# A change to a kernel

A Trainium2 kernel in Tile. Each change is traced through the code before it is run; then its result is given, and at the end why.

## The inputs

From the reference program:

~~~python
D_MODEL = 1024
BATCH = 1
SEQ = 1024
DEPTH = 1
N_MIXERS = 2
MLSTM_HEADS = 4
MLSTM_DQK = D_MODEL // (2 * MLSTM_HEADS)
MLSTM_DV = D_MODEL // MLSTM_HEADS
MLSTM_QK = MLSTM_HEADS * MLSTM_DQK
MLSTM_V = MLSTM_HEADS * MLSTM_DV
MLSTM_IN = 2 * MLSTM_QK + 2 * MLSTM_V + 2 * MLSTM_HEADS
CHUNK = 64
SCONV_WIDTH = D_MODEL
CONV_K = 3
D_FF = 2816
EPS = 1e-6
kernel_name = "xlstm_shortconv_convffn_hybrid"
_drawn_inputs = setup_inputs
def setup_inputs(seed: int = 0) -> dict:
    key = jax.random.key(seed)
    ks = jax.random.split(key, 24)
    f32 = jnp.float32
    def nrm(k, shape, scale):
        return jax.random.normal(k, shape, f32) * scale
    def gain(k, shape):
        return 1.0 + 0.02 * jax.random.normal(k, shape, f32)
    b_i = 0.1 * jax.random.normal(ks[3], (MLSTM_HEADS,), f32)
    b_f = 3.0 + 0.5 * jax.random.normal(ks[4], (MLSTM_HEADS,), f32)
    return {
        "x": jax.random.normal(ks[0], (BATCH, SEQ, D_MODEL), f32),
        "l0_norm_mix": gain(ks[1], (D_MODEL,)),
        "l0_mlstm_w_in": nrm(ks[2], (D_MODEL, MLSTM_IN), D_MODEL ** -0.5),
        "l0_mlstm_b_gates": jnp.concatenate([b_i, b_f]),
        "l0_mlstm_head_norm": gain(ks[5], (MLSTM_HEADS, MLSTM_DV)),
        "l0_mlstm_w_out": nrm(ks[6], (MLSTM_V, D_MODEL), MLSTM_V ** -0.5),
        "l0_norm_ffn": gain(ks[7], (D_MODEL,)),
        "l0_ffn_w_up": nrm(ks[8], (D_MODEL, 2 * D_FF), D_MODEL ** -0.5),
        "l0_ffn_conv_w": nrm(ks[9], (CONV_K, 2 * D_FF), CONV_K ** -0.5),
        "l0_ffn_conv_b": nrm(ks[10], (2 * D_FF,), 0.02),
        "l0_ffn_w_down": nrm(ks[11], (D_FF, D_MODEL), D_FF ** -0.5),
        "l1_norm_mix": gain(ks[12], (D_MODEL,)),
        "l1_sconv_w_in": nrm(ks[13], (D_MODEL, 3 * SCONV_WIDTH), D_MODEL ** -0.5),
        "l1_sconv_conv_w": nrm(ks[14], (CONV_K, SCONV_WIDTH), CONV_K ** -0.5),
        "l1_sconv_conv_b": nrm(ks[15], (SCONV_WIDTH,), 0.02),
        "l1_sconv_w_out": nrm(ks[16], (SCONV_WIDTH, D_MODEL), SCONV_WIDTH ** -0.5),
        "l1_norm_ffn": gain(ks[17], (D_MODEL,)),
        "l1_ffn_w_up": nrm(ks[18], (D_MODEL, 2 * D_FF), D_MODEL ** -0.5),
        "l1_ffn_conv_w": nrm(ks[19], (CONV_K, 2 * D_FF), CONV_K ** -0.5),
        "l1_ffn_conv_b": nrm(ks[20], (2 * D_FF,), 0.02),
        "l1_ffn_w_down": nrm(ks[21], (D_FF, D_MODEL), D_FF ** -0.5),
        "final_norm": gain(ks[22], (D_MODEL,)),
    }
def setup_inputs(seed=0):
    import zlib
    import numpy as np
    out = dict(_drawn_inputs(seed))
    spreads = {}
    factors = {'l0_mlstm_head_norm': 5.104,
     'l0_norm_ffn': 4.199,
     'l0_ffn_conv_b': 4.31,
     'final_norm': 2.818}
    for name, (base, spread) in spreads.items():
        noise = np.random.default_rng([zlib.crc32(name.encode()), seed]).standard_normal(out[name].shape)
        drawn = base * np.exp(spread * noise) if base else spread * noise
        out[name] = __import__('jax').numpy.asarray(drawn.astype(out[name].dtype))
    for name, factor in factors.items():
        out[name] = (out[name] * factor).astype(out[name].dtype)
    return out
~~~

## The kernel

This version passes the check below. Parts that the changes do not touch are left out, as marked.

~~~python
from contextlib import ExitStack, nullcontext
import concourse.bass as bass
import concourse.tile as tile
from concourse import mybir
from concourse.masks import make_identity
from concourse._compat import with_exitstack
F32 = mybir.dt.float32
F32R = mybir.dt.float32r
BF16 = mybir.dt.bfloat16
AF = mybir.ActivationFunctionType
ALU = mybir.AluOpType
PSUM = bass.MemoryType.PSUM
DRAM = bass.MemoryType.DRAM
P = 128
T = 1024
D = 1024
H = 4
DQK = 128
DV = 256
QK = 512
VW = 1024
DFF = 2816
EPS = 1e-6
NT = T // P
NK = D // P
NF = DFF // P
C_K = QK
C_V = 2 * QK
C_O = C_V + VW
C_G = C_O + VW
X_FLIP = 4
HS_LAG = 5
HS_AHEAD = 2
def bcast(ap, n=P):
    return bass.AP(ap.tensor, ap.offset, [[0, n]] + [list(d) for d in ap.ap])
# ... lines 36 to 52 left out
):
# ... lines 54 to 58 left out
    w_up_v = w_up.rearrange("(a p k) n -> p a k n", a=2, p=P)
    w_down_v = w_down.rearrange("(k p) n -> p k n", p=P)
    const = ctx.enter_context(tc.tile_pool(name="const", bufs=1))
    small = ctx.enter_context(tc.tile_pool(name="small", bufs=2))
    big = ctx.enter_context(tc.tile_pool(name="big", bufs=6))
    rawp = ctx.enter_context(tc.tile_pool(name="rawp", bufs=3))
    wp = ctx.enter_context(tc.tile_pool(name="wp", bufs=5))
    a4 = ctx.enter_context(tc.tile_pool(name="a4", bufs=4))
    gp = ctx.enter_context(tc.tile_pool(name="gp", bufs=1))
    dram = ctx.enter_context(tc.tile_pool(name="dram", bufs=1, space=DRAM))
    d2_cm = tc.tile_pool(name="d2", bufs=17)
    d2 = d2_cm.__enter__()
    ident = const.tile([P, P], F32, name="ident")
    make_identity(nc, ident)
    one = const.tile([1, P], F32, name="one")
    nc.vector.memset(one, 1.0)
    mhalf = const.tile([P, 2], F32, name="mhalf")
    nc.vector.memset(mhalf, -0.5)
    maskub = const.tile([P, P], F32, name="maskub")
# ... lines 78 to 81 left out
    )
    def after(i):
        return tc.issue_after(i.ins) if i is not None else nullcontext()
    full = slice(None)
    dma_mark = [None]
    dma_last = [None]
    def split(src_aps, shape, behind=None, raw=None):
        if raw is None:
            raw = rawp.tile([P, 1056], F32, name="raw", tag="raw")
        hi = wp.tile([P, 1056], F32R, name="whi", tag="wh")
        lo = wp.tile([P, 1056], F32R, name="wlo", tag="wl")
        n = shape[0] * shape[1]
        view = lambda t: t[:, :n].rearrange("p (a b) -> p a b", b=shape[1])
        rv, hv, lv = view(raw), view(hi), view(lo)
# ... lines 96 to 104 left out
        return hv, lv
    def mm3(ps, a, b, first, last, chain=False):
        nc.tensor.matmul(ps, a[0], b[1], start=first, stop=False, skip_group_check=chain)
        nc.tensor.matmul(ps, a[0], b[0], start=False, stop=False, skip_group_check=chain)
        return nc.tensor.matmul(ps, a[1], b[0], start=False, stop=last, skip_group_check=chain)
    def rstd_of(ss, n, width, name):
        r = small.tile([P, n], F32, name=name)
        nc.gpsimd.tensor_scalar(
            out=r, in0=ss, scalar1=1.0 / width, scalar2=EPS, op0=ALU.mult, op1=ALU.add
        )
        nc.gpsimd.tensor_tensor(r, r, mhalf[:, :n], op=ALU.pow)
        return r
    def transposed(src, dst, cols, kbase, nblk, pool, tag, bufs, step=1):
        ps = pool.tile([P, 512], F32, name="tp", tag=tag, bufs=bufs)
        for i in range(nblk):
            blk = src[:, i * P:(i + 1) * P] if step == 1 else src.rearrange("t (p k) -> t k p", k=step)[:, i]
            nc.tensor.transpose(ps[:, i * P:(i + 1) * P], blk, ident)
        psv = ps.rearrange("p (a b) -> p a b", b=P)
        hd = dst[0][:, kbase:kbase + nblk, cols]
        ih = nc.scalar.copy(hd, psv)
        return ih, nc.vector.tensor_sub(dst[1][:, kbase:kbase + nblk, cols], psv, hd.bitcast(F32))
    def flip_out(a, src, buf):
        nc.sync.dma_start(
            out=bass.AP(buf.tensor, buf.offset + a * P, [[2 * P, P], [2 * P * P, 4], [1, P]]), in_=src
        )
    def flip_in(buf, dst, cols_, r, f, behind=(None, None)):
        nc.sync.dma_start(out=r, in_=buf)
        with after(behind[1]):
            nc.vector.transpose(
                f.rearrange("p (k j b) -> p b k j", k=NK, b=4),
                r.rearrange("p (b a i k) -> p (b a) k i", b=4, a=2, k=4),
            )
        fv = f.rearrange("p (k t) -> p k t", k=NK)
        hd = dst[0][:, :, cols_]
        with after(behind[0]):
            nc.scalar.copy(hd, fv)
        return nc.vector.tensor_sub(dst[1][:, :, cols_], fv, hd.bitcast(F32))
    def big_pair(name):
        return (
            big.tile([P, NK, 512], F32R, name=name + "h", tag="t16"),
            big.tile([P, NK, 512], F32R, name=name + "l", tag="t16"),
        )
    psa_cm = tc.tile_pool(name="psa", bufs=2, space=PSUM, reuse_waits="tile")
    psa = psa_cm.__enter__()
    bg = const.tile([P, 2 * H], F32, name="bg")
    sq_mark = [None]
    def rms_scale(halves, name, behind=None):
        junk = const.tile([P, 512], BF16, name="junk", tag="junk")
        ss2 = small.tile([P, 2], F32, name="ss2")
        with after(behind):
            for n in range(2):
                sq = nc.scalar.activation(junk, halves[n], AF.Square, scale=1.0 / 32.0, accum_out=ss2[:, n:n + 1])
        sq_mark[0] = sq
        r = small.tile([P, 1], F32, name=name)
        nc.gpsimd.tensor_scalar(
            out=r, in0=ss2[:, 0:1], scalar1=ss2[:, 1:2], scalar2=EPS, op0=ALU.add, op1=ALU.add
        )
        nc.gpsimd.tensor_tensor(r, r, mhalf[:, :1], op=ALU.pow)
        return r
    def norm_rows(t, xt, behind):
        hv = [xt[:, n * 512:(n + 1) * 512] for n in range(2)]
        r = rms_scale(hv, "rstd1", behind)
        for n in range(2):
            last = nc.vector.scalar_tensor_tensor(
                out=hv[n], in0=hv[n], scalar=r, in1=g_ps[n], op0=ALU.mult, op1=ALU.mult
            )
        return last
    yT = [big_pair("yT0"), big_pair("yT1")]
    def load_x(t):
        xt = a4.tile([P, D], F32, name="xt", tag="a4")
        with after(dma_mark[0]):
            nc.sync.dma_start(out=xt, in_=x2[t * P:(t + 1) * P])
        return xt
    grow = a4.tile([1, D], F32, name="grow", tag="a4")
    nc.sync.dma_start(out=grow, in_=norm_mix.rearrange("(a b) -> a b", a=1))
    x0 = a4.tile([P, D], F32, name="xt", tag="a4")
# ... lines 181 to 183 left out
    warm = psa.tile([P, 512], F32, name="warm", tag="pc", bufs=4)
# ... lines 185 to 187 left out
    with after(wi):
        for n in range(2):
            gt = psa.tile([P, 512], F32, name="g_ps", tag="pc", bufs=4)
            nc.tensor.matmul(gt, one, grow[:, n * 512:(n + 1) * 512], start=True, stop=True)
            g_ps.append(gt)
    gn = const.tile([P, NT, 2 * H], F32, name="gn")
    v_aug = {}
    def v_tile(p, t):
        vt = d2.tile([P, 2, 258], F32, name="vt", tag="d2")
        nc.vector.memset(vt[:, :, 256:258], 1.0)
        v_aug[p, t] = vt
        return vt
    x_d = [dram.tile([P, D], F32, name=f"x_d{t}") for t in range(NT)]
    xf = []
    def prep(t, behind=None):
# ... lines 203 to 205 left out
        if t >= X_FLIP:
            for a in range(2):
                flip_out(a, xt[:, a * 512:(a + 1) * 512], x_d[t][:, :])
            if not xf:
                xf.append(big.tile([P, 4, D], F32, name="xf", tag="t16"))
# ... lines 211 to 215 left out
    def ystat(t, k):
        half, cols = t // 4, slice((t % 4) * P, (t % 4 + 1) * P)
        return yT[half][0][:, k, cols], yT[half][1][:, k, cols]
    def v0(t):
        pa = psa.tile([P, 264], F32, name="pv0", tag="pa")
        pb = psa.tile([P, 256], F32, name="pv1", tag="pb")
        for ps, w in ((pa, wv0[0]), (pb, wv0[1])):
            for k in range(NK):
                mm3(ps, ystat(t, k), (w[k // 4][0][:, k % 4], w[k // 4][1][:, k % 4]), k == 0, k == NK - 1)
        vt = v_tile(0, t)
        nc.vector.tensor_copy(vt[:, 0, :256], pa[:, :256])
        nc.vector.tensor_add(gn[:, t, :], pa[:, 256:264], bg)
        nc.vector.tensor_copy(vt[:, 1, :256], pb)
# ... lines 229 to 238 left out
    raw_b = [big.tile([P, 1024], F32, name=f"raw_b{kq}", tag="t16") for kq in range(2)]
# ... lines 240 to 252 left out
    gate_cm = tc.tile_pool(name="gate", side="right", bufs=1)
    gate = gate_cm.__enter__()
    z = gate.tile([P, NT, H], F32, name="zabs")
    lf = gate.tile([P, NT, H], F32, name="lf")
    li = gate.tile([P, NT, H], F32, name="li")
# ... lines 258 to 262 left out
    R = NT * H
# ... lines 264 to 267 left out
    def v1(t):
        pa = psa.tile([P, 512], F32, name="pv2", tag="pa" if t % 2 else "pb")
        for k in range(NK):
            w = wv1[k // 2]
            mm3(pa, ystat(t, k), (w[0][:, k % 2], w[1][:, k % 2]), k == 0, k == NK - 1)
        vt = v_tile(1, t)
        nc.scalar.copy(vt[:, :, :256], pa.rearrange("p (a b) -> p a b", a=2))
    v1(0)
    gps = psa.tile([P, 512], F32, name="gps", tag="pc", bufs=4)
    nc.tensor.transpose(gps[:R, 0:P], li.rearrange("p a b -> p (a b)"), ident)
    nc.tensor.transpose(gps[:R, P:2 * P], lf.rearrange("p a b -> p (a b)"), ident)
    rows = gate.tile([R, 2, P], F32, name="rows")
    nc.vector.tensor_copy(rows.rearrange("p a b -> p (a b)"), gps[:R, :2 * P])
    ones_r = gate.tile([R, P], F32, name="ones_r")
    nc.vector.memset(ones_r, 1.0)
    ab = gate.tile([R, 3, P], F32, name="ab")
# ... lines 284 to 286 left out
    ends = gate.tile([R, 2], F32, name="ends")
# ... lines 288 to 290 left out
    gps2 = psa.tile([P, 512], F32, name="gps2", tag="pc", bufs=4)
    nc.tensor.transpose(gps2[:1, 0:R], ends[:, 0:1], ident[:R, :R])
    nc.tensor.transpose(gps2[:1, R:2 * R], ends[:, 1:2], ident[:R, :R])
    er = gate.tile([1, 2, H, NT], F32, name="er")
    nc.vector.tensor_copy(er, gps2[:1, :2 * R].rearrange("p (a c h) -> p a h c", a=2, h=H))
    mch = gate.tile([1, H, NT + 1], F32, name="mch")
# ... lines 297 to 301 left out
    mrow = gate.tile([1, NT, H], F32, name="mrow")
    nc.vector.tensor_copy(mrow, mch[:, :, :NT].rearrange("p h c -> p c h"))
    v1(2)
    gps3 = psa.tile([P, 512], F32, name="gps3", tag="pc", bufs=4)
    nc.tensor.matmul(gps3[:R, 0:1], mrow.rearrange("p c h -> p (c h)"), one[:, 0:1], start=True, stop=True)
    mprev = gate.tile([R, 1], F32, name="mprev")
    nc.vector.tensor_copy(mprev, gps3[:R, 0:1])
    mt = gate.tile([R, P], F32, name="mt")
    nc.vector.scalar_tensor_tensor(out=mt, in0=ab[:, 2], scalar=mprev, in1=ab[:, 0], op0=ALU.max, op1=ALU.add)
    bc = gate.tile([R, 2, P], F32, name="bc")
    nc.vector.tensor_sub(bc[:, 0], ab[:, 0], mt)
    nc.scalar.activation(bc[:, 1], bc[:, 0], AF.Exp, bias=mprev)
    ea = gate.tile([R, P], F32, name="ea")
    nc.scalar.activation(ea, mt, AF.Exp, scale=-1.0)
    v1(3)
    gps4 = psa.tile([P, 512], F32, name="gps4", tag="pc", bufs=4)
    nc.tensor.transpose(gps4[:, 0:R], ab[:, 1], ident[:R, :R])
    nc.tensor.transpose(gps4[:, R:2 * R], ea, ident[:R, :R])
    cols = const.tile([P, 2, NT, H], F32, name="cols")
    nc.vector.tensor_copy(cols.rearrange("p a c h -> p (a c h)"), gps4[:, :2 * R])
    scr = [dram.tile([R, P], F32, name=f"scr{i}") for i in range(2)]
    nc.sync.dma_start(out=scr[0], in_=bc[:, 0])
    nc.sync.dma_start(out=scr[1], in_=bc[:, 1])
    def rows_bcast(i, c, h0, nh):
        s = scr[i][c * H + h0:c * H + h0 + nh, :]
        return bass.AP(s.tensor, s.offset, [[0, P], [P, nh], [1, P]])
    decay = {}
    def decay_quad(p, q):
        dt_ = a4.tile([P, 4, 2, P], F32, name="dmat", tag="a4")
        s = scr[0][4 * q * H + 2 * p:4 * q * H + 2 * p + 1, :]
        nc.sync.dma_start(out=dt_, in_=bass.AP(s.tensor, s.offset, [[0, P], [H * P, 4], [1, 2 * P]]))
        for i in range(4):
            for j in range(2):
                nc.vector.scalar_tensor_tensor(
                    out=dt_[:, i, j], in0=dt_[:, i, j], scalar=cols[:, 0, 4 * q + i, 2 * p + j:2 * p + j + 1],
                    in1=maskub, op0=ALU.add, op1=ALU.add,
                )
        dv = dt_.rearrange("p i j t -> p (i j t)")
# ... lines 340 to 342 left out
    cwr = a4.tile([NF * 2, 4, P], F32, name="cwr", tag="a4")
    nc.sync.dma_start(out=cwr[:, :3], in_=conv_w.rearrange("t (m c) -> m t c", c=P))
    nc.sync.dma_start(out=cwr[:, 3], in_=conv_b.rearrange("(m c) -> m c", c=P))
    cwp = psa.tile([P, 4, 2 * NF], F32, name="cwp", tag="pc", bufs=4)
    for i in range(4):
        nc.tensor.transpose(cwp[:, i], cwr[:, i], ident[:2 * NF, :2 * NF])
    cw = const.tile([P, 4, 2 * NF], F32, name="cw")
    nc.vector.tensor_copy(cw, cwp)
# ... lines 351 to 354 left out
    qT = big.tile([P, H, T], F32, name="qT", tag="t16")
    kT = big.tile([P, H, T], F32, name="kT", tag="t16")
    def stat_w(src, col, behind=None):
        cs = slice(col, col + P)
        return split([(slice(4 * a, 4 * a + 4), full, src[:, a, :, cs]) for a in range(2)], (NK, P), behind)
    for h in range(H):
        for isq in (True, False):
            w = stat_w(w_in_v, h * DQK + (0 if isq else C_K))
            ps = [psa.tile([P, 512], F32, name="pqk", tag=tg) for tg in ("pa", "pb")]
            for half in range(2):
                for k in range(NK):
                    mm3(ps[half], (w[0][:, k], w[1][:, k]), (yT[half][0][:, k], yT[half][1][:, k]), k == 0, k == NK - 1)
            for half in range(2):
                sl = slice(half * 512, half * 512 + 512)
                if isq:
                    nc.scalar.mul(qT[:, h, sl], ps[half], float(DQK) ** -0.5)
                else:
                    nc.vector.tensor_copy(kT[:, h, sl], ps[half])
    hn = gp.tile([P, H * DV], F32, name="hn", tag="g")
    with after(dma_mark[0]):
        nc.sync.dma_start(out=hn, in_=bcast(head_norm.rearrange("h d -> (h d)")))
    dma_mark[0] = None
    gate_cm.__exit__(None, None, None)
    mix_cm = tc.tile_pool(name="mix", side="right", bufs=2, reuse_waits="tile")
    mix = mix_cm.__enter__()
    hs_t = {}
    wo = {}
    def o_weights(p):
        wo[p] = [
            split([(full, slice(0, 512), w_in_v[:, kp // 2, kp % 2 * 2:kp % 2 * 2 + 2, C_O + 512 * p:C_O + 512 * p + 512])], (2, 512))
            for kp in range(4)
        ]
    def o_gate(p, c):
        ps = psa.tile([P, 512], F32, name="po", tag="pa")
        for k in range(NK):
            w = wo[p][k // 2]
            mark = mm3(ps, ystat(c, k), (w[0][:, k % 2], w[1][:, k % 2]), k == 0, k == NK - 1)
        hs = d2.tile([P, 516], F32, name="hs", tag="d2")
        nc.scalar.activation(hs[:, :512], ps, AF.Sigmoid)
        nc.gpsimd.tensor_tensor(hs[:, :512], hs[:, :512], hn[:, p * 512:(p + 1) * 512], op=ALU.mult)
        hs_t[p, c] = hs
        return mark
    c32 = mix.tile([P, 2, 258], F32, name="c32", bufs=1)
    state = [None]
    hs_mark = []
    def hi_lo(dst, src):
        nc.scalar.copy(dst[0], src)
        nc.vector.tensor_sub(dst[1], src, dst[0].bitcast(F32))
    def front(p, c):
        cs = slice(c * P, (c + 1) * P)
        h0 = 2 * p
        dm = decay.pop((p, c))
        more = c + 1 < NT
        nsk = 2 if more else 1
        sk = psa.tile([P, 2, 2, P], F32, name="sk", tag="pb")
        for j in range(2):
            nc.tensor.matmul(sk[:, 0, j], kT[:, h0 + j, cs], qT[:, h0 + j, cs], start=True, stop=True)
        if more:
            for j in range(2):
                nc.tensor.transpose(sk[:, 1, j], kT[:, h0 + j, cs], ident)
        dec = qs = None
        v = a4.tile([P, 2, 2, 258], F32R, name="vhl", tag="a4")
# ... lines 417 to 420 left out
        skx = mix.tile([P, 2, 2, 2, P], F32R, name="skx", bufs=1)
        hi_lo((skx[:, 0, :nsk], skx[:, 1, :nsk]), sk[:, :nsk])
        if c:
            scb = mix.tile([P, 2, P], F32, name="scb")
            nc.sync.dma_start(out=scb, in_=rows_bcast(1, c, h0, 2))
            dec = small.tile([P, 2, 1], F32, name="dec")
            nc.vector.tensor_copy(dec, scb[:, :, P - 1:P])
            nc.vector.tensor_mul(scb, qT[:, h0:h0 + 2, cs], scb)
            qs = mix.tile([P, 2, 2, P], F32R, name="qs", bufs=1)
            hi_lo((qs[:, 0], qs[:, 1]), scb)
        return skx, qs, v, dec
    def back(p, c, skx, qs, v, dec):
# ... lines 433 to 435 left out
        if more:
            for j in range(2):
                kv = psa.tile([P, 258], F32, name="kv", tag="pc", bufs=4)
                mm3(kv, (skx[:, 0, 1, j], skx[:, 1, 1, j]), (v[:, 0, j], v[:, 1, j]), True, True)
                if c == 0:
                    nc.vector.tensor_copy(c32[:, j], kv)
                else:
                    nc.vector.scalar_tensor_tensor(
                        out=c32[:, j], in0=c32[:, j], scalar=dec[:, j], in1=kv, op0=ALU.mult, op1=ALU.add
                    )
        den = small.tile([P, 2], F32, name="den")
        nums = []
        for j in range(2):
            num = psa.tile([P, 258], F32, name="num", tag="pc", bufs=4)
            mm3(num, (skx[:, 0, 0, j], skx[:, 1, 0, j]), (v[:, 0, j], v[:, 1, j]), True, c == 0)
            if c:
                mm3(num, (qs[:, 0, j], qs[:, 1, j]), (prev[:, 0, j], prev[:, 1, j]), False, True)
            nums.append(num)
        if more:
            state[0] = mix.tile([P, 2, 2, 258], F32R, name="cst", bufs=1)
            hi_lo((state[0][:, 0], state[0][:, 1]), c32)
        ss = small.tile([P, 2], F32, name="ssh")
        junk = const.tile([P, 512], BF16, name="junk2", tag="junk")
        for j in range(2):
            ej = cols_e[:, c, h0 + j:h0 + j + 1]
            nc.vector.scalar_tensor_tensor(
                out=den[:, j:j + 1], in0=nums[j][:, 256:257], scalar=-1.0, in1=ej, op0=ALU.mult, op1=ALU.max
            )
            nc.vector.tensor_max(den[:, j:j + 1], nums[j][:, 256:257], den[:, j:j + 1])
        rden = small.tile([P, 2], F32, name="rden")
        nc.vector.reciprocal(rden, den)
        for j in range(2):
            nc.scalar.activation(
                junk[:, :256], nums[j][:, :256], AF.Square, scale=rden[:, j:j + 1], accum_out=ss[:, j:j + 1]
            )
        r = rstd_of(ss, 2, DV, "rstdh")
        f = small.tile([P, 2], F32, name="fh")
        nc.vector.tensor_mul(f, rden, r)
        hs = hs_t[p, c]
        for j in range(2):
            sl = slice(j * 256, j * 256 + 256)
            mark = nc.vector.scalar_tensor_tensor(
                out=hs[:, sl], in0=nums[j][:, :256], scalar=f[:, j:j + 1], in1=hs[:, sl], op0=ALU.mult, op1=ALU.mult
            )
        hs_mark.append(mark)
# ... lines 481 to 484 left out
    def out_weights(n, behind=None):
        return [
            split([(full, slice(0, 512), w_out_v[:, kp // 2, kp % 2 * 2:kp % 2 * 2 + 2, 512 * n:512 * n + 512])], (2, 512), behind if kp == 1 else None)
            for kp in range(4)
        ]
    add_mark = [None]
    def out_proj(n, t, w):
        half, cols_ = t // 4, slice((t % 4) * P, (t % 4 + 1) * P)
        xt = d2.tile([P, 516], F32, name="x1", tag="d2")
        nc.sync.dma_start(out=xt[:, :512], in_=x2[t * P:(t + 1) * P, n * 512:(n + 1) * 512])
        ps = psa.tile([P, 512], F32, name="pout", tag="pa")
        for k in range(NK):
            mark = mm3(ps, (hsT[half][0][:, k, cols_], hsT[half][1][:, k, cols_]),
                (w[k // 2][0][:, k % 2], w[k // 2][1][:, k % 2]), k == 0, k == NK - 1)
        add_mark[0] = nc.vector.tensor_add(xt[:, :512], xt[:, :512], ps)
        x1[n, t] = xt
        return mark
    hs_d = [dram.tile([P, D], F32, name=f"hs_d{t}") for t in range(NT)]
    y_d = [dram.tile([P, D], F32, name=f"y_d{t}") for t in range(NT)]
    def hs_tr(t, pool, tag):
        if t % 4 == 0:
            hsT[t // 4] = big_pair(f"hsT{t // 4}")
        cols_ = slice((t % 4) * P, (t % 4 + 1) * P)
        flip_in(
            hs_d[t][:, :], hsT[t // 4], cols_, pool.tile([P, D], F32, name="flip_r", tag=tag),
            a4.tile([P, D], F32, name="flip_f", tag="a4"),
        )
    steps = [(p, c) for p in range(2) for c in range(NT)]
    o_weights(0)
    o_gate(0, 0)
    for i, (p, c) in enumerate(steps):
        parts = front(p, c)
        if i + 1 < len(steps):
            if steps[i + 1] == (1, 0):
                o_weights(1)
            mark = o_gate(*steps[i + 1])
        else:
            w = out_weights(0, (None, hs_mark[-2]))
            mark = out_proj(0, 0, w)
        with after(mark):
            back(p, c, *parts)
        if (p, c) in ((0, 3), (0, 4)):
            decay_quad(1, c - 3)
        if p and c >= HS_LAG:
            hs_tr(c - HS_LAG, a4, "a4")
    mix_cm.__exit__(None, None, None)
    flip_cm = tc.tile_pool(name="flip", side="right", bufs=3, reuse_waits="tile")
    flip = flip_cm.__enter__()
    g_ffn = gp.tile([P, D], F32, name="g_ffn", tag="g")
    nc.sync.dma_start(out=g_ffn, in_=bcast(norm_ffn))
    for t in range(1, NT):
        if t == 1:
            for t2 in range(NT - HS_LAG, HS_AHEAD + 1):
                hs_tr(t2, flip, "r")
        if HS_AHEAD < t + HS_AHEAD < NT:
            hs_tr(t + HS_AHEAD, flip, "r")
        out_proj(0, t, w)
    w = out_weights(1)
    NQ = 4
    HF = NF // 2
    x1_d = [dram.tile([P, D], F32, name=f"x1_d{t}") for t in range(NT)]
    h_d = [dram.tile([P, 7 * 512], F32, name=f"h_d{k}") for k in range(HF)]
    yc = {}
    half_t = {}
    b21 = {}
    def combo(name):
        yc[name] = big.tile([P, 2, NQ, 512], F32R, name="yc_" + name, tag="t16")
    def put(name, t, src, behind=None):
        cols_ = slice((t % 4) * P, (t % 4 + 1) * P)
        hd = yc[name][:, 0, :, cols_]
        sv = src.rearrange("p (k t) -> p k t", k=NQ)
        with after(behind):
            nc.scalar.copy(hd, sv)
        return nc.vector.tensor_sub(yc[name][:, 1, :, cols_], sv, hd.bitcast(F32))
    def ffn_norm(t):
        y = a4.tile([P, D], F32, name="y2", tag="a4")
        r = rms_scale([x1[n, t][:, :512] for n in range(2)], "rstd3")
        for n in range(2):
            sl = slice(n * 512, n * 512 + 512)
            nc.vector.scalar_tensor_tensor(
                out=y[:, sl], in0=x1[n, t][:, :512], scalar=r, in1=g_ffn[:, sl], op0=ALU.mult, op1=ALU.mult
            )
            if t < NT - 1:
                flip_out(n, y[:, sl], y_d[t][:, :])
            nc.sync.dma_start(out=x1_d[t][:, sl], in_=x1[n, t][:, :512])
        return y
    def halves(t):
        lo_k = d2.tile([P, 516], F32, name="f0", tag="d2")[:, :512]
        if t < 4:
            if t % 2 == 0:
                b21[t // 2] = a4.tile([P, 2, 512], F32, name="b21", tag="a4")
            hi_k = b21[t // 2][:, t % 2]
        else:
            hi_k = d2.tile([P, 516], F32, name="f1", tag="d2")[:, :512]
        half_t[t] = [lo_k, hi_k]
        return half_t[t]
    def flip_halves(t):
        r = flip.tile([P, D], F32, name="flip_r", tag="r")
        nc.sync.dma_start(out=r, in_=y_d[t][:, :])
        rv = r.rearrange("p (b a i k) -> p a b k i", b=4, a=2, k=4)
        for a, dst in enumerate(halves(t)):
            nc.vector.transpose(dst.rearrange("p (k j b) -> p b k j", k=4, b=4), rv[:, a])
    def turn_halves(t, y):
        for a, dst in enumerate(halves(t)):
            ps = psa.tile([P, 512], F32, name="tp", tag="pc", bufs=4)
            yv = y[:, a * 512:(a + 1) * 512].rearrange("t (p k) -> t k p", k=4)
            for i in range(4):
                nc.tensor.transpose(ps[:, i * P:(i + 1) * P], yv[:, i], ident)
            nc.scalar.copy(dst, ps)
    def mix_a(t):
        f = half_t[t]
        if t < 4:
            if t == 0:
                combo("b11")
                combo("b21")
            put("b11", t, f[0])
            put("b21", t, f[1])
            return
        if t == 4:
            combo("b22")
            combo("t1")
        g = half_t[t - 4]
        nc.vector.tensor_sub(g[0], f[0], g[0])
        put("t1", t, g[0])
        nc.vector.tensor_sub(g[0], f[1], g[0])
        nc.vector.tensor_sub(f[0], f[1], f[0])
        nc.vector.tensor_sub(g[1], g[1], g[0])
        put("b22", t, f[1])
    ys = {}
    for t in range(NT):
        out_proj(1, t, w)
        ys[t] = ffn_norm(t)
        if t >= 2:
            flip_halves(t - 2)
            mix_a(t - 2)
    flip_halves(NT - 2)
    mix_a(NT - 2)
    flip_cm.__exit__(None, None, None)
    sp_cm = tc.tile_pool(name="sp", side="right", bufs=1, reuse_waits="tile")
    sp = sp_cm.__enter__()
    def prep_load(j):
        rg, rv = [rawp.tile([P, 1056], F32, name="raw", tag="raw") for _ in range(2)]
        for r, m in ((rg, j), (rv, NF + j)):
            v = r[:, :1024].rearrange("p (k c) -> p k c", c=P)
            for a in range(2):
                nc.sync.dma_start(out=v[:, a * NQ:(a + 1) * NQ], in_=w_up_v[:, a, :, m * P:(m + 1) * P])
        return rg[:, :1024], rv[:, :1024]
    def pieces(src):
        n = src.shape[1]
        hi = wp.tile([P, 1056], F32R, name="whi", tag="wh")
        lo = wp.tile([P, 1056], F32R, name="wlo", tag="wl")
        nc.scalar.copy(hi[:, :n], src)
        nc.vector.tensor_sub(lo[:, :n], src, hi[:, :n].bitcast(F32))
        return [(hi[:, i * 512:(i + 1) * 512], lo[:, i * 512:(i + 1) * 512]) for i in range(n // 512)]
    def prep_first(j):
        rg, rv = prep_load(j)
        a11, a12 = pieces(rg)
        return rg, rv, a11, a12
    def prep_rest(rg, rv, a11, a12):
        s23 = sp.tile([P, 1024], F32, name="s23")
        s4 = sp.tile([P, 512], F32, name="s4")
        g0, g1, v0_, v1_ = rg[:, :512], rg[:, 512:], rv[:, :512], rv[:, 512:]
        nc.vector.tensor_sub(s23[:, 512:], g0, v0_)
        nc.vector.tensor_add(v0_, v0_, v1_)
        s1, a22 = pieces(rv)
        nc.vector.tensor_sub(s23[:, :512], v0_, g0)
        nc.vector.tensor_sub(s4, g1, s23[:, :512])
        s2, s3 = pieces(s23)
        s4 = pieces(s4)[0]
        return {1: (a11, "b11"), 2: (a12, "b21"), 3: (s4, "b22"), 4: (a22, "t4"), 5: (s1, "t1"), 6: (s2, "t2"), 7: (s3, "t3")}
    def product(ps, w, name, first):
        yv = yc[name]
        for k in range(NQ):
            ks = slice(k * P, (k + 1) * P)
            mm3(ps, (w[0][:, ks], w[1][:, ks]), (yv[:, 0, k], yv[:, 1, k]), first and k == 0, k == NQ - 1, True)
    def early(w):
        x = psa.tile([P, 512], F32, name="px", tag="pb")
        product(x, w[2], "b11", True)
        y = psa.tile([P, 512], F32, name="py", tag="pc", bufs=4)
        product(y, w[3], "b21", True)
        return x, y
    first = {}
    for j in (0, HF):
        first[j] = prep_first(j)
    bank = {j: early(first[j]) for j in first}
    turn_halves(NT - 1, ys[NT - 1])
    mix_a(NT - 1)
    ready = {0: prep_rest(*first[0])}
    for name, src in (("t2", 0), ("t3", 1)):
        combo(name)
        for t in range(4):
            put(name, t, half_t[t + 4 * src][0])
    d2_cm.__exit__(None, None, None)
    late_cm = tc.tile_pool(name="late", bufs=1, reuse_waits="tile")
    late = late_cm.__enter__()
    yc["t4"] = late.tile([P, 2, NQ, 512], F32R, name="yc_t4")
    for t in range(4):
        put("t4", t, half_t[t][1])
    def up(j, ops, banks):
        ug = late.tile([P, 1028], F32, name="ug", tag="ug", bufs=2)
        uv = late.tile([P, 1028], F32, name="uv", tag="uv", bufs=2)
        for u in (ug, uv):
            nc.gpsimd.memset(u[:, :2], 0.0)
        g0, g1, v0_, v1_ = ug[:, 2:514], ug[:, 514:1026], uv[:, 2:514], uv[:, 514:1026]
        if banks is None:
            x = psa.tile([P, 512], F32, name="px", tag="pb")
            product(x, *ops[1], True)
        else:
            x, y = banks
        nc.scalar.copy(g0, x)
        z = psa.tile([P, 512], F32, name="pz", tag="pa")
        product(z, *ops[5], True)
        nc.scalar.copy(v1_, z)
        product(x, *ops[6], False)
        nc.scalar.copy(g1, x)
        if banks is None:
            y = psa.tile([P, 512], F32, name="py", tag="pc", bufs=4)
            product(y, *ops[2], True)
        nc.vector.tensor_add(g0, g0, y)
        product(x, *ops[7], False)
        nc.vector.tensor_add(v1_, v1_, x)
        product(z, *ops[3], False)
        nc.vector.tensor_add(g1, g1, z)
        product(x, *ops[4], False)
        nc.scalar.copy(v0_, x)
        return ug, uv
    def act(j, us):
        accs = []
        for m, u in zip((j, NF + j), us):
            acc = a4.tile([P, T], F32, name="acc", tag="a4")
            nc.scalar.activation(acc, u[:, 2:1026], AF.Identity, bias=cw[:, 3, m:m + 1], scale=cw[:, 2, m:m + 1])
            for d, tap in ((1, 1), (2, 0)):
                nc.vector.scalar_tensor_tensor(
                    out=acc, in0=u[:, 2 - d:1026 - d], scalar=cw[:, tap, m:m + 1], in1=acc, op0=ALU.mult, op1=ALU.add
                )
            accs.append(acc)
        ga, va = accs
        nc.scalar.activation(ga, ga, AF.Silu)
        nc.vector.tensor_mul(va, ga, va)
        return va
    def h_pair(k, h0, h1):
        hx = sp.tile([P, 3, 512], F32, name="hx")
        a11, a21, a12, a22 = h0[:, :512], h0[:, 512:], h1[:, :512], h1[:, 512:]
        nc.vector.tensor_sub(hx[:, 1], a11, a21)
        nc.vector.tensor_add(a21, a21, a22)
        nc.sync.dma_start(out=h_d[k][:, 2 * 512:4 * 512], in_=h1)
        nc.sync.dma_start(out=h_d[k][:, :2 * 512], in_=h0)
        nc.vector.tensor_sub(hx[:, 0], a21, a11)
        nc.vector.tensor_sub(hx[:, 2], a12, hx[:, 0])
        nc.sync.dma_start(out=h_d[k][:, 4 * 512:], in_=hx.rearrange("p a b -> p (a b)"))
    order = [j for k in range(HF) for j in (k, HF + k)]
    hold = None
    for i, j in enumerate(order):
        us = up(j, ready.pop(j), bank.pop(j, None))
        if i + 1 < len(order):
            nj = order[i + 1]
            ready[nj] = prep_rest(*(first.pop(nj) if nj in first else prep_first(nj)))
        h = act(j, us)
        if j < HF:
            hold = h
        else:
            h_pair(j - HF, hold, h)
    late_cm.__exit__(None, None, None)
    tb_cm = tc.tile_pool(name="tb", bufs=1, reuse_waits="tile")
    tb = tb_cm.__enter__()
    g_fin = gp.tile([P, D], F32, name="g_fin", tag="g")
    nc.sync.dma_start(out=g_fin, in_=bcast(final_norm))
    keep = [big.tile([P, 4, D], F32, name=f"keep{i}", tag="t16") for i in range(3)]
    xr = [big.tile([P, 4, D], F32, name=f"xr{i}", tag="t16") for i in range(2)]
    tw = [tb.tile([P, 512], F32, name=f"tw{k}") for k in range(HF)]
    def load_x1():
        for t in range(NT):
            nc.sync.dma_start(out=xr[t // 4][:, t % 4], in_=x1_d[t][:, :])
    def x1v(t, n):
        return xr[t // 4][:, t % 4, n * 512:(n + 1) * 512]
    A_COL = {1: 0, 5: 1, 2: 2, 4: 3, 6: 4, 7: 5, 3: 6}
    N0, N1 = slice(0, 512), slice(512, D)
    def operands(q, k):
        raw = rawp.tile([P, 1056], F32, name="raw", tag="raw")
        a, b = raw[:, :512], raw[:, 512:1024]
        c = A_COL[q] * 512
        nc.sync.dma_start(out=a, in_=h_d[k][:, c:c + 512])
        b11, b22 = keep[k // 4][:, k % 4, :512], keep[k // 4][:, k % 4, 512:]
        src = b
        if q == 1:
            nc.sync.dma_start(out=b11, in_=w_down_v[:, k, N0])
            src = b11
        elif q == 5:
            nc.sync.dma_start(out=b, in_=w_down_v[:, k, N1])
            src = tw[k]
            nc.vector.tensor_sub(src, b, b11)
        elif q == 6:
            nc.sync.dma_start(out=b22, in_=w_down_v[:, HF + k, N1])
            src = tw[k]
            nc.vector.tensor_sub(src, b22, src)
        elif q == 3:
            src = b22
        elif q == 7:
            nc.sync.dma_start(out=b, in_=w_down_v[:, k, N1])
            nc.vector.tensor_sub(b, b22, b)
        else:
            nc.sync.dma_start(out=b, in_=w_down_v[:, HF + k, N0])
            if q == 4:
                nc.vector.tensor_sub(b, b, tw[k])
        if src is b:
            return pieces(raw[:, :1024])
        hi = wp.tile([P, 1056], F32R, name="whi", tag="wh")
        lo = wp.tile([P, 1056], F32R, name="wlo", tag="wl")
        for i, v in enumerate((a, src)):
            sl = slice(i * 512, i * 512 + 512)
            nc.scalar.copy(hi[:, sl], v)
            nc.vector.tensor_sub(lo[:, sl], v, hi[:, sl].bitcast(F32))
        return [(hi[:, i * 512:(i + 1) * 512], lo[:, i * 512:(i + 1) * 512]) for i in range(2)]
    def block(ps, ab, i, first, last):
        (ah, al), b = ab
        ts_ = slice(i * P, (i + 1) * P)
        mm3(ps, (ah[:, ts_], al[:, ts_]), b, first, last, True)
    fin = {}
    def final_a(t, add):
        xv = [x1v(t, n) for n in range(2)]
        y = a4.tile([P, D], F32, name="yo", tag="a4")
        eng = nc.vector if t == NT - 1 else nc.gpsimd
        eng.tensor_tensor(y[:, :512], xv[0], g_fin[:, :512], op=ALU.mult)
        fin[t] = (y, rms_scale(xv, "rstdf"))
    def final_b(t):
        y, r = fin[t]
        o = out2[t * P:(t + 1) * P]
        nc.scalar.activation(y[:, :512], y[:, :512], AF.Copy, scale=r)
        nc.scalar.dma_start(out=o[:, :512], in_=y[:, :512])
        nc.vector.scalar_tensor_tensor(
            out=y[:, 512:], in0=x1v(t, 1), scalar=r, in1=g_fin[:, 512:], op0=ALU.mult, op1=ALU.mult
        )
        nc.sync.dma_start(out=o[:, 512:], in_=y[:, 512:])
    def four(tags):
        return [psa.tile([P, 512], F32, name="pd", tag=tg, bufs=4 if tg == "pc" else 2) for tg in tags]
    X = four(("pc",) * 4)
    plan = ((1, "x", True, 0, 0), (5, "z", True, 4, 1), (6, "x", False, 0, 1), (3, "z", False, 0, 1),
            (7, "x", False, 4, 1), (2, "y", True, 0, 0), (4, "x", False, 4, 0))
    LAST = 4
    for q, which, new, t0, n in plan:
        if which == "x":
            ps = X
        elif new:
            ps = ZY = four(("pa", "pa", "pb", "pb"))
        else:
            ps = ZY
        tail = []
        for k in range(HF):
            ab = operands(q, k)
            if q == 4 and k >= HF - LAST:
                tail.append(ab)
                continue
            for i in range(4):
                block(ps[i], ab, i, new and k == 0, k == HF - 1)
            if q == 1 and k == 0:
                load_x1()
            if q == 4 and 0 < k <= 4:
                final_a(k - 1, None)
                final_b(k - 1)
        for i in range(4):
            for m, ab in enumerate(tail):
                block(ps[i], ab, i, False, m == LAST - 1)
            xv = x1v(t0 + i, n)
            add = nc.vector.tensor_add(xv, xv, ps[i])
            if q == 4:
                final_a(t0 + i, add)
                if i:
                    with after(add):
                        final_b(t0 + i - 1)
    final_b(NT - 1)
    tb_cm.__exit__(None, None, None)
    sp_cm.__exit__(None, None, None)
    psa_cm.__exit__(None, None, None)
_INS = [
    'x', 'l0_norm_mix', 'l0_mlstm_w_in', 'l0_mlstm_b_gates', 'l0_mlstm_head_norm', 'l0_mlstm_w_out',
    'l0_norm_ffn', 'l0_ffn_w_up', 'l0_ffn_conv_w', 'l0_ffn_conv_b', 'l0_ffn_w_down', 'final_norm',
]
_OUTS = [((1, 1024, 1024), 'float32')]
def kernel(**inputs):
# ... lines 864 to 870 left out
    for name in _INS:
        a = _np.ascontiguousarray(inputs[name])
        arrays[f"in_{name}_dram"] = a
        args.append(nc.dram_tensor(f"in_{name}_dram", a.shape, _mybir.dt.from_np(a.dtype), kind="ExternalInput").ap())
    for i, (shape, dtype) in enumerate(_OUTS):
        dt = _mybir.dt.from_np(_np.dtype(dtype))
        args.append(nc.dram_tensor(f"out_{i}_dram", shape, dt, kind="ExternalOutput").ap())
    with _tile.TileContext(nc) as tc:
        xlstm_convffn(tc, *args)
    r = _run(nc, [arrays], core_ids=[0])
# ... lines 881 to 883 left out
~~~

## The check

Each version is built for the chip and then run in the instruction-level simulator with its race detector on. The run must end, and the outputs must be finite and agree with the reference within bounds. A version can fail by a data race, a semaphore race, a deadlock, NaN or inf, wrong values, a read of memory that it has not written, or a refusal by the build. The simulator fills memory that was never written with NaN and refuses most reads of bytes that still belong to an earlier tile. Tile gives a tile its slot at its first write; tiles of one tag take their slots in the order in which the code first writes them, while other ready work may be reordered; a deadlock over slots is found when the kernel is built.

## Change 1, to the kernel above

~~~diff
--- before.py
+++ after.py
@@ -528,7 +528,9 @@
         if p and c >= HS_LAG:
             hs_tr(c - HS_LAG, a4, "a4")
     mix_cm.__exit__(None, None, None)
-    flip_cm = tc.tile_pool(name="flip", side="right", bufs=3, reuse_waits="tile")
+    ugp_cm = tc.tile_pool(name="ugp", side="right", bufs=1, reuse_waits="tile")
+    ugp = ugp_cm.__enter__()
+    flip_cm = tc.tile_pool(name="flip", side="right", bufs=2, reuse_waits="tile")
     flip = flip_cm.__enter__()
     g_ffn = gp.tile([P, D], F32, name="g_ffn", tag="g")
     nc.sync.dma_start(out=g_ffn, in_=bcast(norm_ffn))
@@ -564,61 +566,55 @@
             nc.vector.scalar_tensor_tensor(
                 out=y[:, sl], in0=x1[n, t][:, :512], scalar=r, in1=g_ffn[:, sl], op0=ALU.mult, op1=ALU.mult
             )
-            if t < NT - 1:
+            if t < 4:
                 flip_out(n, y[:, sl], y_d[t][:, :])
             nc.sync.dma_start(out=x1_d[t][:, sl], in_=x1[n, t][:, :512])
         return y
-    def halves(t):
-        lo_k = d2.tile([P, 516], F32, name="f0", tag="d2")[:, :512]
-        if t < 4:
-            if t % 2 == 0:
-                b21[t // 2] = a4.tile([P, 2, 512], F32, name="b21", tag="a4")
-            hi_k = b21[t // 2][:, t % 2]
-        else:
-            hi_k = d2.tile([P, 516], F32, name="f1", tag="d2")[:, :512]
-        half_t[t] = [lo_k, hi_k]
-        return half_t[t]
     def flip_halves(t):
         r = flip.tile([P, D], F32, name="flip_r", tag="r")
         nc.sync.dma_start(out=r, in_=y_d[t][:, :])
         rv = r.rearrange("p (b a i k) -> p a b k i", b=4, a=2, k=4)
-        for a, dst in enumerate(halves(t)):
+        if t % 2 == 0:
+            b21[t // 2] = a4.tile([P, 2, 512], F32, name="b21", tag="a4")
+        f = [d2.tile([P, 516], F32, name="f0", tag="d2")[:, :512], b21[t // 2][:, t % 2]]
+        for a, dst in enumerate(f):
             nc.vector.transpose(dst.rearrange("p (k j b) -> p b k j", k=4, b=4), rv[:, a])
+        half_t[t] = f
+        if t == 0:
+            combo("b11")
+            combo("b21")
+        put("b11", t, f[0])
+        put("b21", t, f[1])
+    def turned(y, a):
+        ps = psa.tile([P, 512], F32, name="tp", tag="pc", bufs=4)
+        yv = y[:, a * 512:(a + 1) * 512].rearrange("t (p k) -> t k p", k=4)
+        for i in range(4):
+            nc.tensor.transpose(ps[:, i * P:(i + 1) * P], yv[:, i], ident)
+        return ps
     def turn_halves(t, y):
-        for a, dst in enumerate(halves(t)):
-            ps = psa.tile([P, 512], F32, name="tp", tag="pc", bufs=4)
-            yv = y[:, a * 512:(a + 1) * 512].rearrange("t (p k) -> t k p", k=4)
-            for i in range(4):
-                nc.tensor.transpose(ps[:, i * P:(i + 1) * P], yv[:, i], ident)
-            nc.scalar.copy(dst, ps)
-    def mix_a(t):
-        f = half_t[t]
-        if t < 4:
-            if t == 0:
-                combo("b11")
-                combo("b21")
-            put("b11", t, f[0])
-            put("b21", t, f[1])
-            return
         if t == 4:
             combo("b22")
             combo("t1")
+        b12, b22 = turned(y, 0), turned(y, 1)
         g = half_t[t - 4]
-        nc.vector.tensor_sub(g[0], f[0], g[0])
+        f = d2.tile([P, 516], F32, name="f0", tag="d2")[:, :512]
+        half_t[t] = [f]
+        nc.vector.tensor_sub(g[0], b12, g[0])
+        nc.scalar.copy(f, b12)
         put("t1", t, g[0])
-        nc.vector.tensor_sub(g[0], f[1], g[0])
-        nc.vector.tensor_sub(f[0], f[1], f[0])
+        put("b22", t, b22)
+        nc.vector.tensor_sub(g[0], b22, g[0])
+        nc.vector.tensor_sub(f, b22, f)
         nc.vector.tensor_sub(g[1], g[1], g[0])
-        put("b22", t, f[1])
     ys = {}
     for t in range(NT):
         out_proj(1, t, w)
         ys[t] = ffn_norm(t)
-        if t >= 2:
+        if 2 <= t < 6:
             flip_halves(t - 2)
-            mix_a(t - 2)
-    flip_halves(NT - 2)
-    mix_a(NT - 2)
+        elif t >= 6:
+            turn_halves(t - 2, ys[t - 2])
+    turn_halves(NT - 2, ys[NT - 2])
     flip_cm.__exit__(None, None, None)
     sp_cm = tc.tile_pool(name="sp", side="right", bufs=1, reuse_waits="tile")
     sp = sp_cm.__enter__()
@@ -657,23 +653,22 @@
         for k in range(NQ):
             ks = slice(k * P, (k + 1) * P)
             mm3(ps, (w[0][:, ks], w[1][:, ks]), (yv[:, 0, k], yv[:, 1, k]), first and k == 0, k == NQ - 1, True)
-    def early(w):
-        x = psa.tile([P, 512], F32, name="px", tag="pb")
+    def early(w, tag, bufs):
+        x = psa.tile([P, 512], F32, name="px", tag=tag, bufs=bufs)
         product(x, w[2], "b11", True)
         y = psa.tile([P, 512], F32, name="py", tag="pc", bufs=4)
         product(y, w[3], "b21", True)
         return x, y
-    first = {}
-    for j in (0, HF):
+    first, bank = {}, {}
+    for j, tag, bufs in ((0, "pb", 2), (HF, "pb", 2), (1, "pc", 4)):
         first[j] = prep_first(j)
-    bank = {j: early(first[j]) for j in first}
+        bank[j] = early(first[j], tag, bufs)
     turn_halves(NT - 1, ys[NT - 1])
-    mix_a(NT - 1)
-    ready = {0: prep_rest(*first[0])}
-    for name, src in (("t2", 0), ("t3", 1)):
+    ready = {0: prep_rest(*first.pop(0))}
+    for name, src in (("t2", 0), ("t3", 4)):
         combo(name)
         for t in range(4):
-            put(name, t, half_t[t + 4 * src][0])
+            put(name, t, half_t[t + src][0])
     d2_cm.__exit__(None, None, None)
     late_cm = tc.tile_pool(name="late", bufs=1, reuse_waits="tile")
     late = late_cm.__enter__()
@@ -681,7 +676,7 @@
     for t in range(4):
         put("t4", t, half_t[t][1])
     def up(j, ops, banks):
-        ug = late.tile([P, 1028], F32, name="ug", tag="ug", bufs=2)
+        ug = (late if j >= HF else ugp).tile([P, 1028], F32, name="ug")
         uv = late.tile([P, 1028], F32, name="uv", tag="uv", bufs=2)
         for u in (ug, uv):
             nc.gpsimd.memset(u[:, :2], 0.0)
@@ -723,7 +718,7 @@
         nc.vector.tensor_mul(va, ga, va)
         return va
     def h_pair(k, h0, h1):
-        hx = sp.tile([P, 3, 512], F32, name="hx")
+        hx = late.tile([P, 3, 512], F32, name="hx")
         a11, a21, a12, a22 = h0[:, :512], h0[:, 512:], h1[:, :512], h1[:, 512:]
         nc.vector.tensor_sub(hx[:, 1], a11, a21)
         nc.vector.tensor_add(a21, a21, a22)
@@ -800,21 +795,33 @@
         ts_ = slice(i * P, (i + 1) * P)
         mm3(ps, (ah[:, ts_], al[:, ts_]), b, first, last, True)
     fin = {}
-    def final_a(t, add):
-        xv = [x1v(t, n) for n in range(2)]
+    finp_cm = tc.tile_pool(name="finp", bufs=1, reuse_waits="tile")
+    finp = finp_cm.__enter__()
+    fss = finp.tile([P, NT, 2], F32, name="fss")
+    def final_sq(t, n):
+        junk = const.tile([P, 512], BF16, name="junk", tag="junk")
+        nc.scalar.activation(junk, x1v(t, n), AF.Square, scale=1.0 / 32.0, accum_out=fss[:, t, n:n + 1])
+    def final_a(t):
         y = a4.tile([P, D], F32, name="yo", tag="a4")
-        eng = nc.vector if t == NT - 1 else nc.gpsimd
-        eng.tensor_tensor(y[:, :512], xv[0], g_fin[:, :512], op=ALU.mult)
-        fin[t] = (y, rms_scale(xv, "rstdf"))
+        n = 1 if t >= 4 else 0
+        nc.gpsimd.tensor_tensor(y[:, n * 512:(n + 1) * 512], x1v(t, n), g_fin[:, n * 512:(n + 1) * 512], op=ALU.mult)
+        r = small.tile([P, 1], F32, name="rstdf")
+        nc.gpsimd.tensor_scalar(
+            out=r, in0=fss[:, t, 0:1], scalar1=fss[:, t, 1:2], scalar2=EPS, op0=ALU.add, op1=ALU.add
+        )
+        nc.gpsimd.tensor_tensor(r, r, mhalf[:, :1], op=ALU.pow)
+        fin[t] = (y, r)
     def final_b(t):
         y, r = fin[t]
         o = out2[t * P:(t + 1) * P]
-        nc.scalar.activation(y[:, :512], y[:, :512], AF.Copy, scale=r)
-        nc.scalar.dma_start(out=o[:, :512], in_=y[:, :512])
+        n = 1 if t >= 4 else 0
+        a, b = slice(n * 512, n * 512 + 512), slice((1 - n) * 512, (1 - n) * 512 + 512)
+        nc.scalar.activation(y[:, a], y[:, a], AF.Copy, scale=r)
         nc.vector.scalar_tensor_tensor(
-            out=y[:, 512:], in0=x1v(t, 1), scalar=r, in1=g_fin[:, 512:], op0=ALU.mult, op1=ALU.mult
+            out=y[:, b], in0=x1v(t, 1 - n), scalar=r, in1=g_fin[:, b], op0=ALU.mult, op1=ALU.mult
         )
-        nc.sync.dma_start(out=o[:, 512:], in_=y[:, 512:])
+        nc.scalar.dma_start(out=o[:, a], in_=y[:, a])
+        (nc.sync if t == NT - 1 else nc.scalar).dma_start(out=o[:, b], in_=y[:, b])
     def four(tags):
         return [psa.tile([P, 512], F32, name="pd", tag=tg, bufs=4 if tg == "pc" else 2) for tg in tags]
     X = four(("pc",) * 4)
@@ -839,21 +846,22 @@
             if q == 1 and k == 0:
                 load_x1()
             if q == 4 and 0 < k <= 4:
-                final_a(k - 1, None)
+                final_a(k - 1)
                 final_b(k - 1)
         for i in range(4):
             for m, ab in enumerate(tail):
                 block(ps[i], ab, i, False, m == LAST - 1)
             xv = x1v(t0 + i, n)
-            add = nc.vector.tensor_add(xv, xv, ps[i])
+            nc.vector.tensor_add(xv, xv, ps[i])
+            if q in (2, 3, 7, 4):
+                final_sq(t0 + i, n)
             if q == 4:
-                final_a(t0 + i, add)
-                if i:
-                    with after(add):
-                        final_b(t0 + i - 1)
-    final_b(NT - 1)
+                final_a(t0 + i)
+                final_b(t0 + i)
+    finp_cm.__exit__(None, None, None)
     tb_cm.__exit__(None, None, None)
     sp_cm.__exit__(None, None, None)
+    ugp_cm.__exit__(None, None, None)
     psa_cm.__exit__(None, None, None)
 _INS = [
     'x', 'l0_norm_mix', 'l0_mlstm_w_in', 'l0_mlstm_b_gates', 'l0_mlstm_head_norm', 'l0_mlstm_w_out',
~~~

### Trace

1. The diff, hunk by hunk.
 - Right side: pool `ugp` (bufs=1) opens before `flip`, and `flip` goes from 3 slots to 2.
 - `ffn_norm`: `flip_out` runs only for t<4.
 - `halves` and `mix_a` are folded into `flip_halves` (t<4) and `turn_halves` (t>=4). The latter takes two `tp` banks of tag `pc`.
 - `early` takes a tag. It now runs for j=0, HF=11 and 1, with the px of j=1 in `pc`. `first.pop(0)` replaces indexing, and t3 reads `half_t[t+4][0]`.
 - `ug` comes from `late` or `ugp`, one slot each. `hx` moves from `sp` to `late`.
 - Final stage: `finp.fss`, `final_sq`, and reworked `final_a` and `final_b`.

2. Space on the right. `flip` plus `ugp` is 8192 + 4112 = 12304 bytes. The earlier `mix` holds 2064 + 4096 + 2048 + 2048 + 4128 = 14384. `sp` falls to 6144. `late` is 16384 + 4112 + 8224 + 6144 = 34864 bytes, against 17 x 2064 = 35088 for `d2`. `finp` adds 64 bytes beside `tb`, whose eleven tw tiles take 22528. Growth is nowhere near a previous peak. The right side nests as ugp, flip, then sp, and exits sp, then ugp. This closes.

3. Do the new halves give the same algebra? For t=4, g = half_t[0]. g[0] = b12-b11 feeds t1. Then g[0] = b22-(b12-b11), which is t2. f = b22-b12 is t3, and g[1] = b21-t2 is t4. The removed block did the same. t3 is now read from half_t[4..7][0], which is f, and the old src of 4*1 was the same index. `put` reads PSUM on ScalarE and VectorE, which is legal. `tensor_sub(g[0], b12, g[0])` has one PSUM operand. The values match.

4. Does anything read the missing y_d[4..7]? `flip_halves` is called for t-2 in 0..3 only, and y_d[0..3] are written. `turn_halves` reads ys[4], ys[5], ys[6] and ys[7] directly. `a4` has four slots: at t=6, y4, y5 and y6 are live, and b21[0] and b21[1] also use a4.
 The a4 order is y0, y1, y2, b21[0], y3, y4, b21[1], y5, y6, y7. y4 is written before b21[1], because b21[1] is created at t=4 in flip_halves(2). b21[0] is read as g[1] by turn_halves(4) and (5), then `put("t4")` reads it much later, so both b21 tiles stay held. That leaves two slots for y. At t=6, y6 needs a slot while y4 and y5 are held.

5. Is step 4 a cycle? y6 is the third y while b21[0], b21[1], y4 and y5 occupy four slots. y4 is released by `turned(y4, a)`, its flip use being absent for t>=4. Those transposes depend on y4 and on `pc` banks only, and other ready work may go ahead of y6. turn_halves(4) writes combos b22 and t1 and a d2 tile, and the transposes need none of these first. b22's transposes need only a bank. So y4 frees its slot and y6 follows. No cycle.

6. PSUM tag `pc`, four banks. `early` holds py0, py11, px1 and py1, which is all four. Then turn_halves(7) wants two `tp` banks. py0 is released by `nc.vector.tensor_add(g0, g0, y)` in up(0). That needs `nc.scalar.copy(g0, x)`, with x from early(0), and g0 lies in `ugp`, which is free without d2's exit. So py0 can be freed before t1 is complete. The first `tp` is then read by a sub and a copy without needing the second, so one bank serves both in turn. This closes.

7. Tags `raw` and `wh`/`wl` under the third `prep_first`. Raw tiles are first written in the order rg0, rv0, rg11, rv11, rg1, rv1, with `rawp` at bufs=3. The `wh` tiles in code order are #1 pieces(rg0), #2 pieces(rg11), #3 pieces(rg1), #4 pieces(rv0), #5 pieces(s23 of 0), #6 pieces(s4 of 0), with `wp` at bufs=5.
 - rg0, rv0 and rg11 fill the three raw slots.
 - rv11 needs one release. rg0 is read by pieces(rg0) and by the subs into s23 and s4. Those subs do not need pieces(rv0), so they can run early and rv11 gets the slot.
 - rg1 is the fifth raw tile and needs a second release, out of rv0, rg11 and rv11.

8. Can rv0 be released? `s1, a22 = pieces(rv)` reads rv0 and writes wh #4. Tiles of one tag are first written in code order, so #4 follows the first write of #3. That write is `nc.scalar.copy(hi[:, :n], src)` on rg1, which needs rg1's DMA, which needs the slot in question. The free wh slots do not help, since the order binds and not the count.

9. Can rg11 or rv11 be released instead? Their last readers are in prep_rest(11), which writes `s23`. `sp` has bufs=1, so that write waits for the first s23's readers, pieces(s23) at wh #5, which stands behind #4 and #3. pieces(rv11) also comes later in the wh order. Both routes lead back to rg1.

10. Does the unchanged order avoid this? Before, only j=0 and 11 were prefetched. The wh order was rg0, rg11, rv0: #2 needs rg11, the third raw tile, which has a slot at once. The fourth raw tile waits for one release only, of rg0 or rv0. No wh tile sat between rg11 and rv0 that needed a fifth raw tile. The cycle is made by the new entry `(1, "pc", 4)`.

11. Final stage, briefly. `fss[:, t, n]` is written for q=3 (n=1, t 0-3), q=7 (n=1, t 4-7), q=2 (n=0, t 0-3) and q=4 (n=0, t 4-7). All sixteen columns are written before `final_a`, each after its last add. For t>=4, y's half n=1 is written on GpSimd from SBUF and scaled on ScalarE, and half 0 is written on VectorE. Both are legal and complete.

12. Weighing. The algebra, space, `pc` banks and final stage hold. The raw and wh circle of steps 7 to 9 exists on every schedule that keeps the first-write order of a tag, and it would be met when slots are assigned at the build. Forecast: a slot deadlock, rg1 waiting for rv0's release and rv0's reader waiting behind rg1's pieces.

Verdict before the run: it deadlocks (chance of passing: 7 in 100).

### Result

The version deadlocked.

~~~text
DeadlockException: Deadlock detected!
Tile ug_4298 (needed by I-4300, InstMemset from kernel.py::682) is waiting for a slot of tag 'ug' (without tag= or offset=, a tile's tag is its name) of pool 'ugp' (bufs=1); all of that tag's slots are held by ug_4090.
Tile raw_3985 (needed by I-3987, InstDMACopy from kernel.py::626) is waiting for a slot of tag 'raw' (without tag= or offset=, a tile's tag is its name) of pool 'rawp' (bufs=3); all of that tag's slots are held by raw_3914, raw_3949, raw_3950.
Tile keep0_7050 (needed by I-7076, InstDMACopy from kernel.py::765) is waiting for a slot of tag 't16' of pool 'big' (bufs=6); all of that tag's slots are held by yc_b11_3611, yc_b21_3612, yc_b22_3807, yc_t1_3808, yc_t2_4059, yc_t3_4068.
Tile s23_4162 (needed by I-4164, InstTensorTensor from kernel.py::643) is waiting for a slot of tag 's23' (without tag= or offset=, a tile's tag is its name) of pool 'sp' (bufs=1); all of that tag's slots are held by s23_4041.
If the tiles on a line above must be live at the same time, raise bufs= for their tag or give some of them another tag.
  line 886, in kernel: with _tile.TileContext(nc) as tc:
~~~

## Trying a fix

Steps 7 to 9 found it: `raw_3985` is rg1, `raw_3914` is rv0, and `raw_3949`, `raw_3950` are rg11, rv11; `s23_4162` is step 9's second `s23`. The repair must write rv0's pieces before rg1's, so `prep_rest` of j=0 belongs before `prep_first(1)`.

~~~diff
--- before.py
+++ after.py
@@ -664,6 +664,7 @@
         first[j] = prep_first(j)
         bank[j] = early(first[j], tag, bufs)
+        if j == HF:
+            ready = {0: prep_rest(*first.pop(0))}
     turn_halves(NT - 1, ys[NT - 1])
-    ready = {0: prep_rest(*first.pop(0))}
     for name, src in (("t2", 0), ("t3", 4)):
         combo(name)
~~~

The `wh` order becomes rg0, rg11, rv0, s23, s4, rg1. The first five fit `wp`, and rg1's pieces take the slot freed by `early` of j=0. Raw tile rg1 needs only rv0's release; rv1 then needs rg11's, whose readers wait for the first `s23` and `s4`, not for rg1. No pool grows. The remaining risk is the four `pc` banks, all held before `turn_halves(NT - 1, ...)`, or a final-stage fault not yet reached. Chance of passing: 84 in 100.

The patched version passed the check.

The run confirms the order cure for the check; the patched version was not run on a chip. The three `early` calls stay. Part of the prefetch still waits: the rg load of j=1 needs rv of j=0 to be split first. The cause's "The repair must write rv0's pieces before rg1's" is too strong: prefetching only the rg tiles, without their rv tiles, would also let rg1 load. No other printed place needs mending.

## Why change 1 failed

The rule that decides is the check's: tiles of one tag are first written in code order. Free `wh` slots therefore do not help a tile whose predecessor has not been written. Before the change the prefetch covered only `(0, HF)`, so the pieces written ahead of `pieces(rv)` of j=0 needed no fifth raw tile. The waiting `ug` and `keep0` tiles are likely consequences, since the patch touches neither tag and the check passes.

On a chip. The build stops while the instructions are being ordered, so no program exists and nothing reaches a chip.

The trace in hindsight. The forecast was right. Steps 7 to 9 decided it, and the holders in the message match them, rg0 being the one released. Step 10 rightly names what protected the earlier kernel.

Step 11 is false in "All sixteen columns are written before `final_a`". For t 0 to 3, `final_a(k - 1)` runs inside the q=4 loop, when twelve are written; the n=0 columns of t 4 to 7 come after it. Each call reads only its own two columns, which are written by then.

Step 6's claim that the `pc` banks close is consistent with both runs: the message lists no waiting `pc` tile, and the patched version keeps the same three `early` calls with their `pc` tiles. The a4 argument of steps 4 and 5 fits the message, which names no a4 tile, and the pass.

To carry over. When a prefetch loop gains a trip, list the first writes of every tag it touches in code order. When a tile waits for a slot of an input pool, check that at least one tile holding a slot there can be freed by consumers whose output tiles do not stand behind one that needs the waiting tile. One such holder is enough: in the patched order `pieces(rv)` of j=11 still stands behind `pieces(rg)` of j=1, but rv0 can be freed first.
